# A change to a kernel

A Trainium2 kernel in Tile for eight cores. Each change is traced through the code before it is run; then its result is given, and at the end why.

## The inputs

From the reference program:

~~~python
D_MODEL = 1024
BATCH = 1
SEQ = 256
DEPTH = 1
DEC_BATCH = 1
DEC_SEQ = 256
PAST_LEN = 128
GRID_W = 64
NA_HEADS = 16
NA_HEAD_DIM = 64
NA_WIDTH = NA_HEADS * NA_HEAD_DIM
WIN_R = 8
WIN_C = 16
QCB = WIN_C
KCB = 2 * WIN_C
NCB = GRID_W // QCB
SSD_EXPAND = 2
D_INNER = SSD_EXPAND * D_MODEL
SSD_HEAD_DIM = 64
SSD_HEADS = D_INNER // SSD_HEAD_DIM
SSD_GROUPS = 8
SSD_STATE = 128
SSD_CONV = 5
SSD_CHUNK = 128
CONV_CH = D_INNER + 2 * SSD_GROUPS * SSD_STATE
MEM_TOKENS = 256
MEM_HEADS = 4
MEM_HEAD_DIM = 256
MEM_WIDTH = MEM_HEADS * MEM_HEAD_DIM
N_BRANCH = 3
D_FF = 2816
IN_SIZES = (NA_WIDTH, NA_WIDTH, NA_WIDTH, MEM_WIDTH, D_INNER, CONV_CH, 2 * SSD_HEADS, N_BRANCH * D_MODEL)
IN_WIDTH = 3 * NA_WIDTH + MEM_WIDTH + D_INNER + CONV_CH + 2 * SSD_HEADS + N_BRANCH * D_MODEL
RMS_EPS = 1e-6
NEG_INF = -1e30
kernel_name = 'hybrid_na_ssd_memory_encoder'
_first_inputs = setup_float32
_narrow_inputs = setup_float32
~~~

The reference program's inputs, by name, type and shape, before any split over the cores:

~~~text
x_prompt: bfloat16 [1, 256, 1024]
x_sample: bfloat16 [1, 256, 1024]
mem_prompt: bfloat16 [1, 256, 1024]
mem_sample: bfloat16 [1, 256, 1024]
ffn1_norm: bfloat16 [1, 1024]
ffn1_w_gate: bfloat16 [1, 1024, 2816]
ffn1_w_up: bfloat16 [1, 1024, 2816]
ffn1_w_down: bfloat16 [1, 2816, 1024]
mix_norm: bfloat16 [1, 1024]
w_in: bfloat16 [1, 1024, 13376]
na_q_norm: bfloat16 [1, 64]
na_k_norm: bfloat16 [1, 64]
na_rpb: bfloat16 [1, 16, 15, 31]
conv_w: bfloat16 [1, 5, 4096]
conv_b: bfloat16 [1, 4096]
dt_bias_f: bfloat16 [1, 32]
dt_bias_b: bfloat16 [1, 32]
a_log_f: bfloat16 [1, 32]
a_log_b: bfloat16 [1, 32]
ssd_d: bfloat16 [1, 32]
ssd_norm: bfloat16 [1, 2048]
mem_norm: bfloat16 [1, 1024]
w_mem_kv: bfloat16 [1, 1024, 2048]
mem_q_norm: bfloat16 [1, 256]
mem_k_norm: bfloat16 [1, 256]
w_br_na: bfloat16 [1, 1024, 1024]
w_br_ssd: bfloat16 [1, 2048, 1024]
w_br_mem: bfloat16 [1, 1024, 1024]
w_out: bfloat16 [1, 1024, 1024]
ffn2_norm: bfloat16 [1, 1024]
ffn2_w_gate: bfloat16 [1, 1024, 2816]
ffn2_w_up: bfloat16 [1, 1024, 2816]
ffn2_w_down: bfloat16 [1, 2816, 1024]
~~~

## The kernel

This version passes the check below. Parts that the changes do not touch are left out, as marked.

~~~python
import numpy as np
import concourse.bass as bass
import concourse.tile as tile
from concourse import mybir
BF = mybir.dt.bfloat16
F32 = mybir.dt.float32
F32R = mybir.dt.float32r
I32 = mybir.dt.int32
AF = mybir.ActivationFunctionType
ALU = mybir.AluOpType
AX = mybir.AxisListType
ALL = ("core_a", "core_b", "hbm")
G8 = [list(range(8))]
EPS = 1e-6
O_Q, O_K, O_V, O_QM, O_Z, O_XS, O_B, O_C, O_DT, O_G = (
    0, 1024, 2048, 3072, 4096, 6144, 8192, 9216, 10240, 10304)
MJ = (128, 128, 96)
def input_shard_spec():
    col = (None, None, ALL)
    return {
        "ffn1_w_gate": col, "ffn1_w_up": col, "ffn1_w_down": col,
        "ffn2_w_gate": col, "ffn2_w_up": col, "ffn2_w_down": col,
        "w_br_na": col, "w_br_ssd": col, "w_br_mem": col, "w_out": col,
        "mix_norm": (None, ALL), "ffn2_norm": (None, ALL), "ssd_norm": (None, ALL),
        "dt_bias_f": (None, ALL), "dt_bias_b": (None, ALL),
        "a_log_f": (None, ALL), "a_log_b": (None, ALL), "ssd_d": (None, ALL),
        "na_rpb": (None, ALL, None, None),
    }
def host_constants():
# ... lines 30 to 38 left out
    na = np.tile(na, (2, 4))
    flip = np.kron(np.eye(2), np.eye(64)[::-1]).astype(np.float32)
    return np.concatenate([ident, tri_f, one, tri_b, na, flip], 1).astype(mybir.dt.np(BF))
def kernel(tc: tile.TileContext, ins: dict, outs: list) -> None:
    nc = tc.nc
    V, S, PE, Q, GP = nc.vector, nc.scalar, nc.tensor, nc.sync, nc.gpsimd
# ... lines 45 to 49 left out
    with ExitStack() as es:
# ... lines 51 to 54 left out
        def W(shape, name, dt=BF):
            return wp.tile(shape, dt, name=name)
        def A(shape, name, dt=BF):
            return ap.tile(shape, dt, name=name)
        def T(s, shape, name, dt=BF, bufs=2, tag=None):
            tag = f"{tag or name}_{s}"
            return tp.tile(shape, dt, name=f"{name}_{s}", tag=tag, bufs=bufs)
        def K1(s, shape, name, dt=F32):
            return T(s, shape, name, dt, 4, "k1")
        def K2(s, shape, name, dt=F32):
            return T(s, shape, name, dt, 2, "k2")
        def KH(s, shape, name, dt=BF):
            return T(s, shape, name, dt, 4, "kh")
        def P(s, shape, name, dt=F32):
            return pm.tile(shape, dt, name=f"p_{name}{s}", tag=f"p{s}")
        with tc.block(name='main', schedule_with_timeline_sim=True):
            with ExitStack() as es2:
# ... lines 72 to 74 left out
                def after(d, other, why):
                    tc.add_manual_dep(d.ins, other.ins.name,
                                      mybir.DependencyInfo(mybir.DependencyClass.Sync, mybir.DependencyReason.DATA),
                                      reason=why)
                def ld(out, in_):
                    d = Q.dma_start(out=out, in_=in_)
                    if len(hist) >= 3:
                        after(d, hist[-3], "bounded load queue")
                    hist.append(d)
                    return d
                pending = []
                def later(out, in_):
                    pending.append((out, in_))
                def release(n, trigger=None):
                    for _ in range(min(n, len(pending))):
                        d = ld(*pending.pop(0))
                        if trigger is not None:
                            after(d, trigger, "exchange first")
                def bcast_row(row, n, parts=128):
                    return bass.AP(tensor=row.tensor, offset=row.offset, ap=[[0, parts], [1, n]])
# ... lines 95 to 99 left out
                def load_tok(src, s):
                    t = ap.tile([128, 2, 1024], BF, name=f"xt{s}", tag=f"xt{s}")
                    ld(t[:], src[0].rearrange("(a p) d -> p a d", p=128))
                    return t
                wg, wu, wd = [None, None], [None, None], [None, None]
                def bcast_row(row, n, parts=128):
                    return bass.AP(tensor=row.tensor, offset=row.offset, ap=[[0, parts], [1, n]])
# ... lines 107 to 111 left out
                def load_tok(src, s):
                    t = ap.tile([128, 2, 1024], BF, name=f"xt{s}", tag=f"xt{s}")
                    ld(t[:], src[0].rearrange("(a p) d -> p a d", p=128))
                    return t
                wg, wu, wd = [None, None], [None, None], [None, None]
                def load_gu(i, put=ld):
                    n = f"ffn{i + 1}_w_"
                    t = wp.tile([128, 6144], BF, name="wgu", tag="wgu")
                    wg[i] = t[:, 0:2816].rearrange("p (a f) -> p a f", a=8)
                    wu[i] = t[:, 2816:5632].rearrange("p (a f) -> p a f", a=8)
                    put(wg[i], ins[n + "gate"][0].rearrange("(a p) f -> p a f", p=128))
                    put(wu[i], ins[n + "up"][0].rearrange("(a p) f -> p a f", p=128))
                def load_d(i, put=ld):
                    wd[i] = wp.tile([128, 8, 3, 128], BF, name="wd", tag="wd")
                    w = ins[f"ffn{i + 1}_w_down"][0].rearrange("(r q) c -> q r c", r=8)
                    put(wd[i][:, :, 0:2, :], w[0:256].rearrange("(p j) r c -> p r j c", j=2))
                    put(wd[i][0:96, :, 2, :], w[256:352])
# ... lines 129 to 133 left out
                D = GP
# ... lines 135 to 159 left out
                for e in range(2):
                    D.dma_start(out=Dcol[64 * e:64 * e + 64, :],
                                in_=bass.AP(tensor=dsrc.tensor, offset=dsrc.offset + e, ap=[[0, 64], [2, 2]]))
                load_gu(0)
                xt[1] = load_tok(x_ins[1], 1)
                load_d(0)
                cst = T(1, [128, 768], "cst", BF, 1, "zs")
                ld(cst[:], consts[:, 128:896])
                xo = T(0, [128, 4, 128], "xo", BF, 1, "s_x1")
# ... lines 169 to 175 left out
                wdt = T(0, [128, 8, 64], "wdt", BF, 1, "s_x0")
                later(wch[:, :, 512:640], win[:, :, bass.ds(pid * 128 + O_B, 128)])
                later(wch[:, :, 640:768], win[:, :, bass.ds(pid * 128 + O_C, 128)])
                later(wch[:, :, 256:512], win[:, :, bass.ds(pid * 256 + O_XS, 256)])
                later(wdt[:], win[:, :, O_DT:O_DT + 64])
                for i, o in enumerate((O_Q, O_K, O_V)):
                    later(wtok[:, :, i * 128:(i + 1) * 128], win[:, :, bass.ds(pid * 128 + o, 128)])
                rpbt = T(0, [64, 2, 448], "rpbt", BF, 1, "zs")
                rsrc = ins["na_rpb"][0]
                for h in range(2):
                    Q.dma_start(out=rpbt[:, h, :].rearrange("p (r c) -> p r c", r=7),
                                in_=bass.AP(tensor=rsrc.tensor, offset=rsrc.offset + h * 465 + 4 * 31 - 48,
                                            ap=[[1, 64], [31, 7], [1, 64]]))
                later(wch[:, :, 0:256], win[:, :, bass.ds(pid * 256 + O_Z, 256)])
                memt = wp.tile([128, 6144], BF, name="memt", tag="wgu")
                mt = memt[:, 0:4096].rearrange("p (s a d) -> p s a d", s=2, a=2)
                um = memt[:, 4096:6144].rearrange("p (k t) -> p k t", k=8)
                for s in range(2):
                    later(mt[:, s], m_ins[s][0].rearrange("(a p) d -> p a d", p=128))
                wkv = wp.tile([128, 8, 512], BF, name="wkv", tag="wkv")
                wkv_in = ins["w_mem_kv"][0].rearrange("(a p) f -> p a f", p=128)
                later(wkv[:, :, 0:256], wkv_in[:, :, bass.ds(head * 256, 256)])
                later(wkv[:, :, 256:512], wkv_in[:, :, bass.ds(head * 256 + 1024, 256)])
                later(wqm[:], win[:, :, bass.ds(head * 256 + O_QM, 256)])
                for b in range(3):
                    later(wch[:, :, (6 + b) * 128:(7 + b) * 128], win[:, :, bass.ds(pid * 128 + O_G + 1024 * b, 128)])
                onec = W([128, 1], "onec")
                V.memset(onec[:], 1.0)
# ... lines 204 to 214 left out
                def gain_cols(i):
                    gps = P(0, [128, 16], "g", BF)
                    PE.transpose(gps[:, 0:8], nrow[0:8, :], idb[0:8, 0:8]) if i == 0 else \
                        PE.transpose(gps[:], nrow[:], idb[0:16, 0:16])
                    V.tensor_copy(gcol[:, 8 * i:8 * i + 8], gps[:, 8 * i:8 * i + 8])
# ... lines 220 to 223 left out
                def rsqrt(s, v, n, tag):
                    y = T(s, [128, n], "rs_y" + tag, F32)
                    a = T(s, [128, n], "rs_a" + tag, F32)
                    yi = y[:].bitcast(I32)
                    V.tensor_scalar(yi, v.bitcast(I32), 1, None, op0=ALU.logical_shift_right)
                    V.tensor_scalar(yi, yi, -1, 1597463007, op0=ALU.mult, op1=ALU.add)
                    for _ in range(2):
                        V.scalar_tensor_tensor(a[:], y[:], -0.5, y[:], op0=ALU.mult, op1=ALU.mult)
                        V.tensor_tensor(a[:], a[:], v, op=ALU.mult)
                        V.scalar_tensor_tensor(y[:], a[:], 1.5, y[:], op0=ALU.add, op1=ALU.mult)
                    return y
                def bcast_tok(s, r, name):
                    dgt = K1(s, [128, 2, 128], "diag", F32R)
                    for t in range(2):
                        V.tensor_scalar(dgt[:, t, :], idf, r[:, t:t + 1], None, op0=ALU.mult)
                    ps = P(s, [128, 256], name)
                    PE.matmul(ps[:], onef[:], dgt[:].rearrange("p t c -> p (t c)"), start=True, stop=True)
                    return ps
                def row_scale(s, v, tag):
                    r = rsqrt(s, v, 2, tag)
                    ps = bcast_tok(s, r, "rb")
                    rB = T(s, [128, 256], "rB", F32, 1)
                    S.copy(rB[:], ps[:])
                    return r, rB
                def both(x):
                    return x.unsqueeze(1).to_broadcast([x.shape[0], 2, 256])
                def gain_transpose(s, src, g0, dst):
                    for q in range(4):
                        ps = P(s, [128, 2, 256], "xT", BF)
                        for c in range(2):
                            for t in range(2):
                                k = 2 * q + c
                                PE.transpose(ps[:, c, 128 * t:128 * t + 128], src(t)[:, 128 * k:128 * k + 128], idb[:])
                        S.mul(dst[:, 2 * q, :], ps[:, 0, :], gcol[:, g0 + 2 * q:g0 + 2 * q + 1])
                        vi = V.tensor_scalar(dst[:, 2 * q + 1, :], ps[:, 1, :], gcol[:, g0 + 2 * q + 1:g0 + 2 * q + 2], None,
                                             op0=ALU.mult)
                    return vi.ins
                def token_var(s, src):
                    ssq = T(s, [128, 2], "n_ssq", F32)
                    j0 = K2(s, [128, 1024], "sqa", BF)
                    S.activation(j0[:], src(0), AF.Square, accum_out=ssq[:, 0:1])
                    j1 = K2(s, [128, 1024], "sqb", BF)
                    V.tensor_tensor_reduce(out=j1[:], in0=src(1), in1=src(1), scale=1.0, scalar=0.0,
                                           op0=ALU.mult, op1=ALU.add, accum_out=ssq[:, 1:2])
                    v = T(s, [128, 2], "n_v", F32)
                    V.tensor_scalar(v[:], ssq[:], 1.0 / 1024, EPS, op0=ALU.mult, op1=ALU.add)
                    return v
                RA = [A([128, 6144], f"RA{s}") for s in range(2)]
                OMt = A([128, 4096], "OMt")
                RBt = A([128, 2, 2080], "RBt")
                RB = [RBt[:, s, :] for s in range(2)]
                H = [RA[s][:, 0:6144].rearrange("p (r j f) -> p r j f", r=8, j=3) for s in range(2)]
                ON = [RA[s][:, 0:2048].rearrange("p (r f) -> p r f", r=8) for s in range(2)]
                OS = [RA[s][:, 2048:6144].rearrange("p (r j f) -> p r j f", r=8, j=2) for s in range(2)]
                OM = OMt[:].rearrange("p (r j f) -> p r j f", r=8, j=2)
                XR = [RB[s].rearrange("p (r f) -> p r f", r=8) for s in range(2)]
                XD = RBt[:].rearrange("p s (r f) -> p s r f", r=8)
                XE = [A([128, 2048], f"XE{s}") for s in range(2)]
                MR = [XE[s][:].rearrange("p (r f) -> p r f", r=8) for s in range(2)]
                OUTB = [RB[s][:, 0:2048].rearrange("p (r t f) -> p r t f", r=8, t=2) for s in range(2)]
                shared = [t[:] for t in RA + [RBt, OMt] + XE]
                cc = es2.enter_context(tc.collective(replica_groups=G8, shared_outs=shared, sems=26))
                semi = iter(cc.sems)
                def bcast(dst, src, pat="R p f -> S p R f", loads=0):
                    sem = next(semi)
                    inc = cc.remote_dma_broadcast_einops(dst, src, remote_sem=sem, repeat=pat)
                    trigger = cc.last_trigger
                    cc.wait_inc(sem, inc, acquire=[dst])
                    release(loads, trigger)
                xres = [A([128, 256], f"xres{s}", F32) for s in range(2)]
                def split_scaled(hi, lo, src, g):
                    S.mul(hi, src, g)
                    V.scalar_tensor_tensor(lo, src, g, hi, op0=ALU.mult, op1=ALU.subtract)
                def residual(s):
                    ps = P(s, [128, 256], "xo", BF)
                    for t in range(2):
                        PE.transpose(ps[:, 128 * t:128 * t + 128], xo[:, 2 * s + t, :], idb[:])
                    S.copy(xres[s][:], ps[:])
                def ffn_up(i, s, X, rB, loads=(0, 0, 0), mid=None):
                    hs = ap.tile([128, 3, 256], BF, name=f"hs{s}", tag=f"hs{s}")
                    for j in range(3):
                        m = MJ[j]
                        csl = slice(j, 256, 2) if j < 2 else slice(256, 352)
                        ps = P(s, [128, 2, 256], "up")
                        for q, w in enumerate((wg[i], wu[i])):
                            for k in range(8):
                                mi = PE.matmul(ps[0:m, q, :], w[:, k, csl], X[:, k, 0:256], start=k == 0, stop=k == 7)
                        if j == 0:
                            rB = rB()
                        gr = K2(s, [128, 2, 256], "f_gr")
                        V.tensor_tensor(gr[0:m], ps[0:m], both(rB[0:m]), op=ALU.mult)
                        th = KH(s, [128, 256], "f_th")
                        ai = S.activation(th[0:m], gr[0:m, 0, :], AF.Tanh, scale=0.5)
                        t2 = K1(s, [128, 256], "f_t2")
                        V.scalar_tensor_tensor(t2[0:m], th[0:m], 1.0, gr[0:m, 0, :], op0=ALU.add, op1=ALU.mult)
                        vi = V.tensor_tensor(hs[0:m, j, :], t2[0:m], gr[0:m, 1, :], op=ALU.mult)
                        bcast(H[s][0:m, :, j, :], hs[0:m, j, :], loads=loads[j])
                        if mid is not None and j == 1:
                            mid()
                        if j == 0:
                            first = mi.ins, ai.ins, vi.ins
                    return first, (mi.ins, ai.ins, vi.ins)
                def send_x(i, s, xf, g, loads=0):
                    xs_ = A([128, 260], f"xsend{i}{s}")
                    ai = S.mul(xs_[:, 0:256], xf[:], g)
                    sq = KH(s, [128, 256], "x_sq")
                    V.tensor_tensor(sq[:], xf[:], xf[:], op=ALU.mult)
                    ps = P(s, [128, 2], "xss")
                    for t in range(2):
                        PE.matmul(ps[:, t:t + 1], sq[:, 128 * t:128 * t + 128], onec[:], start=True, stop=True)
                    vi = V.tensor_copy(xs_[:, 256:260].bitcast(F32), ps[:])
                    bcast(XR[s].bitcast(I32), xs_[:].bitcast(I32), loads=loads)
                    return vi.ins, ai.ins
                def recv_norm(i, s):
                    X = XR[s]
                    v = T(s, [128, 2], "rn_v", F32)
                    V.tensor_reduce(v[:], X[:, :, 256:260].bitcast(F32).rearrange("p r t -> p t r"), op=ALU.add, axis=AX.X)
                    V.tensor_scalar(v[:], v[:], 1.0 / 1024, EPS, op0=ALU.mult, op1=ALU.add)
                    r, rB = row_scale(s, v[:], "x")
                    ev = evs[:, s, :]
                    if i == 0:
                        V.tensor_scalar(ev, v[:], EPS, None, op0=ALU.mult)
                    return X, r, rB, ev
                def ffn1_down(s):
                    ps = P(s, [128, 256], "dn")
                    n = 0
                    for j in range(3):
                        for r in range(8):
                            PE.matmul(ps[:], wd[0][0:MJ[j], r, j, :], H[s][0:MJ[j], r, j, :], start=n == 0, stop=n == 23)
                            n += 1
                    x1 = xres[s]
                    V.scalar_tensor_tensor(x1[:], ps[:], 0.25, xres[s][:], op0=ALU.mult, op1=ALU.add)
                    return x1
                evs = A([128, 2, 2], "evs", F32)
                kTm = A([128, 2, 2, 256], "kTm")
                vm = A([128, 2, 256], "vm")
                def mem_kv(s):
                    def src(t):
                        return mt[:, bass.ds(half, 1), t, :].rearrange("p o d -> p (o d)")
                    gain_transpose(s, src, 8, um)
                    v = token_var(s, src)
                    rm = rsqrt(s, v[:], 2, "n")
                    ev = T(s, [128, 2], "mk_ev", F32)
                    V.tensor_scalar(ev[:], v[:], EPS, None, op0=ALU.mult)
                    kn = K2(s, [128, 2, 256], "kn", F32)
                    ssq = T(s, [128, 2], "mk_s", F32)
                    pss = []
                    for t in range(2):
                        ps = P(s, [128, 512], "kv")
                        for k in range(8):
                            PE.matmul(ps[:], um[:, k, 128 * t:128 * t + 128], wkv[:, k, :], start=k == 0, stop=k == 7)
                        S.mul(vm[:, t, :], ps[:, 256:512], rm[:, t:t + 1])
                        junk = KH(s, [128, 256], "mk_j")
                        S.activation(junk[:], ps[:, 0:256], AF.Square, accum_out=ssq[:, t:t + 1])
                        pss.append(ps)
                    V.scalar_tensor_tensor(ssq[:], ssq[:], 1.0 / 256, ev[:], op0=ALU.mult, op1=ALU.add)
                    r = rsqrt(s, ssq[:], 2, "mk")
                    for t in range(2):
                        V.tensor_scalar(kn[:, t, :], pss[t][:, 0:256], r[:, t:t + 1], None, op0=ALU.mult)
                    pst = P(s, [128, 2, 256], "kT")
                    for t in range(2):
                        for j in range(2):
                            PE.transpose(pst[:, j, 128 * t:128 * t + 128], kn[:, t, 128 * j:128 * j + 128], idf)
                    for j in range(2):
                        split_scaled(kTm[:, j, 0, :], kTm[:, j, 1, :], pst[:, j, :], cols[:, 32 + j:33 + j])
                def load_branch():
                    wo = W([128, 8, 128], "wo")
                    wbr = wp.tile([128, 32, 128], BF, name="wkv", tag="wkv")
                    wbn, wbs = wbr[:, 0:8, :], wbr[:, 8:24, :]
                    wbm = wbr[:, 24:32, :].rearrange("p (h j) c -> p h j c", j=2)
                    later(wbn, ins["w_br_na"][0].rearrange("(k p) c -> p k c", p=128))
                    later(wbs, ins["w_br_ssd"][0].rearrange("(k p) c -> p k c", p=128))
                    later(wbm, ins["w_br_mem"][0].rearrange("(h p j) c -> p h j c", p=128, j=2))
                    later(wo[:], ins["w_out"][0].rearrange("(k p) c -> p k c", p=128))
                    return wo, wbn, wbs, wbm
                def mem_attn(s):
                    ps = P(s, [128, 2, 256], "mq")
                    for t in range(2):
                        for k in range(8):
                            PE.matmul(ps[:, t, :],
                                      XD[:, bass.ds(half, 1), k, 128 * t:128 * t + 128].rearrange("p o c -> p (o c)"),
                                      wqm[:, k, :], start=k == 0, stop=k == 7)
                    ssq = T(s, [128, 2], "mk_s", F32)
                    for t in range(2):
                        junk = KH(s, [128, 256], "mk_j")
                        S.activation(junk[:], ps[:, t, :], AF.Square, accum_out=ssq[:, t:t + 1])
                    eh = evs[:, bass.ds(half, 1), :].rearrange("p o c -> p (o c)")
                    V.scalar_tensor_tensor(ssq[:], ssq[:], 1.0 / 256, eh, op0=ALU.mult, op1=ALU.add)
                    r = rsqrt(s, ssq[:], 2, "mk")
                    qn = K2(s, [128, 2, 256], "m_qn")
                    for t in range(2):
                        V.tensor_scalar(qn[:, t, :], ps[:, t, :], r[:, t:t + 1], None, op0=ALU.mult)
                    pst = P(s, [128, 2, 256], "mqT")
                    for j in range(2):
                        for t in range(2):
                            PE.transpose(pst[:, j, 128 * t:128 * t + 128], qn[:, t, 128 * j:128 * j + 128], idf)
                    qT = K2(s, [128, 2, 2, 256], "mq_T", BF)
                    for j in range(2):
                        split_scaled(qT[:, j, 0, :], qT[:, j, 1, :], pst[:, j, :], gsc[:, 3 + j:4 + j])
                    ss = P(s, [128, 2, 256], "ms")
                    mx = T(s, [128, 2], "m_mx", F32)
                    l = T(s, [128, 2], "m_l", F32)
                    p = K1(s, [128, 2, 256], "m_p", BF)
                    for t in range(2):
                        n = 0
                        for a, b in ((0, 0), (1, 0), (0, 1)):
                            for j in range(2):
                                PE.matmul(ss[:, t, :], qT[:, j, a, 128 * t:128 * t + 128], kTm[:, j, b, :],
                                          start=n == 0, stop=n == 5)
                                n += 1
                    V.tensor_reduce(mx[:], ss[:], op=ALU.max, axis=AX.X, negate=True)
                    for t in range(2):
                        S.activation(p[:, t, :], ss[:, t, :], AF.Exp, bias=mx[:, t:t + 1], accum_out=l[:, t:t + 1])
                    V.reciprocal(l[:], l[:])
                    for t in range(2):
                        V.tensor_scalar(p[:, t, :], p[:, t, :], l[:, t:t + 1], None, op0=ALU.mult)
                    ppt = P(s, [128, 2, 256], "mpT", BF)
                    for t in range(2):
                        for u in range(2):
                            PE.transpose(ppt[:, u, 128 * t:128 * t + 128], p[:, t, 128 * u:128 * u + 128], idb[:])
                    pT = K1(s, [128, 2, 256], "m_pT", BF)
                    S.copy(pT[:], ppt[:])
                    po = P(s, [128, 2, 256], "mo")
                    for j in range(2):
                        for u in range(2):
                            PE.matmul(po[:, j, :], vm[:, u, j:256:2], pT[:, u, :], start=u == 0, stop=u == 1)
                    om = A([128, 2, 256], "om")
                    S.copy(om[:], po[:])
                    bcast(OM, om[:], "R p j f -> S p R j f")
                def tok_proj(s, X, rt, ev):
                    qkT = A([128, 2, 256], f"qkT{s}")
                    vt = A([128, 2, 128], f"vt{s}")
                    dtx = A([128, 2, 8], f"dtx{s}", F32)
                    ssq = T(s, [128, 2, 4], "qk_s", F32)
                    pss = []
                    for t in range(2):
                        ps = P(s, [128, 392], "tok")
                        for k in range(8):
                            PE.matmul(ps[:], X[:, k, 128 * t:128 * t + 128], wtok[:, k, :], start=k == 0, stop=k == 7)
                        V.scalar_tensor_tensor(dtx[:, t, :], ps[:, 384:392], rt[:, t:t + 1], dtbf[:], op0=ALU.mult, op1=ALU.add)
                        sq = K1(s, [128, 256], "qk_sq")
                        S.activation(sq[:], ps[:, 0:256], AF.Square)
                        S.mul(vt[:, t, :], ps[:, 256:384], rt[:, t:t + 1])
                        V.tensor_reduce(ssq[:, t, :], sq[:].rearrange("p (g c) -> p g c", g=4), op=ALU.add, axis=AX.X)
                        V.tensor_scalar(ssq[:, t, :], ssq[:, t, :], 1.0 / 64, ev[:, t:t + 1], op0=ALU.mult, op1=ALU.add)
                        pss.append(ps)
                    r = rsqrt(s, ssq[:].rearrange("p t g -> p (t g)"), 8, "qk")
                    qkn = K2(s, [128, 2, 256], "qkn", F32)
                    for t in range(2):
                        V.tensor_tensor(qkn[:, t, :].rearrange("p (g c) -> p g c", g=4),
                                        pss[t][:, 0:256].rearrange("p (g c) -> p g c", g=4),
                                        r[:, 4 * t:4 * t + 4].unsqueeze(2).to_broadcast([128, 4, 64]), op=ALU.mult)
                    pst = P(s, [128, 2, 256], "qkT")
                    for t in range(2):
                        for i in range(2):
                            PE.transpose(pst[:, i, 128 * t:128 * t + 128], qkn[:, t, 128 * i:128 * i + 128], idf)
                    S.mul(qkT[:, 0, :], pst[:, 0, :], gsc[:, 2:3])
                    S.mul(qkT[:, 1, :], pst[:, 1, :], gk_na)
                    return qkT, vt, dtx
                def na_attn(s, qkT, vt):
                    mx = T(s, [128, 4], "na_mx", F32)
                    nm = T(s, [128, 4], "na_nm", F32)
                    l = T(s, [128, 4], "na_l", F32)
                    ph = []
                    for h in range(2):
                        ps = P(s, [128, 2, 256], "nas")
                        hp = slice(64 * h, 64 * h + 64)
                        for qt in range(2):
                            PE.matmul(ps[:, qt, :], qkT[hp, 0, 128 * qt:128 * qt + 128], qkT[hp, 1, :], start=True, stop=True)
                        sc = K2(s, [128, 2, 256], "na_s", F32)
                        p = T(s, [128, 2, 256], "na_p")
                        for qt in range(2):
                            i = 2 * h + qt
                            V.tensor_tensor_reduce(out=sc[:, qt, :], in0=ps[:, qt, :], in1=nab[:, i, :], scale=1.0,
                                                   scalar=-1e30, op0=ALU.add, op1=ALU.max, accum_out=mx[:, i:i + 1])
                        V.tensor_scalar(nm[:, 2 * h:2 * h + 2], mx[:, 2 * h:2 * h + 2], -1.0, None, op0=ALU.mult)
                        for qt in range(2):
                            i = 2 * h + qt
                            S.activation(p[:, qt, :], sc[:, qt, :], AF.Exp, bias=nm[:, i:i + 1], accum_out=l[:, i:i + 1])
                        V.reciprocal(l[:, 2 * h:2 * h + 2], l[:, 2 * h:2 * h + 2])
                        for qt in range(2):
                            i = 2 * h + qt
                            V.tensor_scalar(p[:, qt, :], p[:, qt, :], l[:, i:i + 1], None, op0=ALU.mult)
                        ph.append(p)
                    po = P(s, [128, 256], "nao")
                    for h in range(2):
                        pst = P(s, [128, 2, 256], "npT", BF)
                        for kt in range(2):
                            for qt in range(2):
                                PE.transpose(pst[:, kt, 128 * qt:128 * qt + 128],
                                             ph[h][:, qt, 128 * kt:128 * kt + 128], idb[:])
                        pT = K1(s, [128, 2, 256], "na_pT", BF)
                        S.copy(pT[:], pst[:])
                        for kt in range(2):
                            PE.matmul(po[64 * h:64 * h + 64, :], vt[:, kt, 64 * h:64 * h + 64], pT[:, kt, :],
                                      start=kt == 0, stop=kt == 1)
                    on = A([128, 256], f"on{s}")
                    S.copy(on[:], po[:])
                    bcast(ON[s], on[:], loads=4 if s == 0 else 0)
                def ch_proj(s, X, c, out):
                    for k in range(8):
                        PE.matmul(out, wch[:, k, 128 * c:128 * c + 128], X[:, k, 0:256], start=k == 0, stop=k == 7)
                def conv_in(s, X, nrm):
                    xr = ap.tile([128, 4, 516], BF, name=f"xt{s}", tag=f"xt{s}")
                    raw, xc = xr[:, :, 0:260], xr[:, :, 260:516]
                    V.memset(raw[:, :, 0:2], 0.0)
                    V.memset(raw[:, :, 258:260], 0.0)
                    for c0 in (2, 0):
                        ps = P(s, [128, 2, 256], "cin")
                        for c in range(2):
                            ch_proj(s, X, 2 + c0 + c, ps[:, c, :])
                        if c0 == 2:
                            nrm = nrm()
                            rB = nrm[2]
                        V.tensor_tensor(raw[:, c0:c0 + 2, 2:258], ps[:], both(rB[:]), op=ALU.mult)
                        pc = P(s, [128, 2, 256], "conv")
                        for c in range(2):
                            for t in range(5):
                                PE.matmul(pc[:, c, :], dg[:, (c0 + c) * 5 + t, :], raw[:, c0 + c, t:t + 256],
                                          start=t == 0, stop=t == 4)
                        for c in range(2):
                            bcol = cwh[:, 20 + c0 + c:21 + c0 + c]
                            th = KH(s, [128, 256], "c_th")
                            S.activation(th[:], pc[:, c, :], AF.Tanh, bias=bcol)
                            y = K1(s, [128, 256], "c_y")
                            S.activation(y[:], pc[:, c, :], AF.Identity, bias=bcol)
                            V.scalar_tensor_tensor(xc[:, c0 + c, :], th[:], 1.0, y[:], op0=ALU.add, op1=ALU.mult)
                    return xc, nrm
                def ssd_dt(s, dtx):
                    z = T(s, [128, 2, 8], "s_z", F32, 1)
                    S.activation(z[:], dtx[:], AF.Abs)
                    S.activation(z[:], z[:], AF.Exp, scale=-1.0)
                    y = T(s, [128, 2, 8], "s_y", F32, 1)
                    w = T(s, [128, 2, 8], "s_w", F32, 1)
                    e = T(s, [128, 2, 8], "s_e", F32, 1)
                    V.scalar_tensor_tensor(y[:], z[:], -0.3069, z[:], op0=ALU.mult, op1=ALU.mult)
                    V.tensor_tensor(y[:], y[:], z[:], op=ALU.add)
                    V.tensor_scalar(w[:], z[:], 1.0, None, op0=ALU.add)
                    for _ in range(2):
                        S.activation(e[:], y[:], AF.Exp, scale=-1.0)
                        V.tensor_tensor(e[:], e[:], w[:], op=ALU.mult)
                        V.scalar_tensor_tensor(y[:], e[:], -1.0, y[:], op0=ALU.add, op1=ALU.add)
                    dt_ = T(s, [128, 2, 8], "s_dt", F32, 1)
                    V.scalar_tensor_tensor(dt_[:], dtx[:], 0.0, y[:], op0=ALU.max, op1=ALU.add)
                    dA = T(s, [128, 2, 8], "s_dA", F32, 1)
                    V.tensor_tensor(dA[:], dt_[:], nea[:].unsqueeze(1).to_broadcast([128, 2, 8]), op=ALU.mult)
                    dAr_ = T(s, [128, 2, 8], "s_dAr", F32R, 1)
                    V.tensor_copy(dAr_[:], dA[:])
                    return dt_, dA, dAr_[:].unsqueeze(3).to_broadcast([128, 2, 8, 128])
                def ssd_decay(s, dA, dAr):
                    E = [XE[s][:, 0:1536].rearrange("p (h c) -> p h c", h=4), T(s, [128, 4, 384], "s_E1", BF, 1)[:]]
                    for j2 in range(2):
                        sgs = []
                        for d in range(2):
                            sg = K2(s, [128, 2, 2, 128], "s_sg", F32R)
                            V.tensor_tensor(sg[:], strict[:, d, :].unsqueeze(1).unsqueeze(1).to_broadcast([128, 2, 2, 128]),
                                            dA[:, :, 4 * d + 2 * j2:4 * d + 2 * j2 + 2].unsqueeze(3).to_broadcast([128, 2, 2, 128]),
                                            op=ALU.mult)
                            sgs.append(sg)
                        for i in range(2):
                            j = 2 * j2 + i
                            sg = sgs[0]
                            pf = P(s, [128, 384], "sf")
                            PE.matmul(pf[:, 0:256], sg[:, 0, i, :], cumf, start=True, stop=False)
                            PE.matmul(pf[:, 128:256], dAr[:, 1, j, :], cumf[:, 0:128], start=False, stop=True)
                            PE.matmul(pf[:, 256:384], sg[:, 1, i, :], cumf[:, 0:128], start=True, stop=True)
                            S.activation(E[0][:, j, :], pf[:], AF.Exp)
                        for i in range(2):
                            j = 2 * j2 + i
                            h = 4 + j
                            sg = sgs[1]
                            pb = P(s, [128, 384], "sb")
                            PE.matmul(pb[:, 128:384], sg[:, 1, i, :], cumb, start=True, stop=False)
                            PE.matmul(pb[:, 128:256], dAr[:, 0, h, :], cumb[:, 128:256], start=False, stop=True)
                            PE.matmul(pb[:, 0:128], sg[:, 0, i, :], cumb[:, 128:256], start=True, stop=True)
                            S.activation(E[1][:, j, :], pb[:], AF.Exp)
                    return E
                def z_gate(s, X, rB):
                    pz = P(s, [128, 2, 256], "z")
                    for j in range(2):
                        ch_proj(s, X, j, pz[:, j, :])
                    gz = K2(s, [128, 2, 256], "gz")
                    V.tensor_tensor(gz[:], pz[:], both(rB[:]), op=ALU.mult)
                    th = T(s, [128, 2, 256], "z_th", BF, 1)
                    S.activation(th[:], gz[:], AF.Tanh, scale=0.5)
                    zs = T(s, [128, 2, 256], "zs", F32, 1)
                    V.scalar_tensor_tensor(zs[:], th[:], 1.0, gz[:], op0=ALU.add, op1=ALU.mult)
                    return zs
                def ssd(s, xc, dt_, E, zs):
                    pcb = P(s, [128, 2, 256], "cb")
                    for st in range(2):
                        PE.matmul(pcb[:, st, :], xc[:, 2, 128 * st:128 * st + 128], xc[:, 3, :], start=True, stop=True)
                    cbF = T(s, [128, 384], "s_cbF", BF, 1)
                    cbB = T(s, [128, 384], "s_cbB", BF, 1)
                    V.tensor_tensor(cbF[:, 0:256], pcb[:, 0, :], mf[:, 0:256], op=ALU.mult)
                    V.tensor_tensor(cbF[:, 256:384], pcb[:, 1, 128:256], mf[:, 256:384], op=ALU.mult)
                    V.tensor_tensor(cbB[:, 0:128], pcb[:, 0, 0:128], mb[:, 0:128], op=ALU.mult)
                    V.tensor_tensor(cbB[:, 128:384], pcb[:, 1, :], mb[:, 128:384], op=ALU.mult)
                    pxt = P(s, [128, 2, 256], "xk", BF)
                    for j in range(2):
                        for t in range(2):
                            PE.transpose(pxt[:, t, 128 * j:128 * j + 128], xc[:, j, 128 * t:128 * t + 128], idb[:])
                    xd = [T(s, [128, 2, 256], f"s_x{d}", BF, 1) for d in range(2)]
                    for d in range(2):
                        V.tensor_tensor(xd[d][:].rearrange("p t (h c) -> p t h c", h=4),
                                        pxt[:].rearrange("p t (h c) -> p t h c", h=4),
                                        dt_[:, :, 4 * d:4 * d + 4].unsqueeze(3).to_broadcast([128, 2, 4, 64]), op=ALU.mult)
                    yz = T(s, [128, 2, 256], "s_yz", BF, 1)
                    sq = T(s, [128, 2, 256], "s_sq", BF, 1)
                    for j in range(2):
                        for d, c in enumerate((cbF, cbB)):
                            V.tensor_tensor(E[d][:, 2 * j:2 * j + 2, :], E[d][:, 2 * j:2 * j + 2, :],
                                            c[:].unsqueeze(1).to_broadcast([128, 2, 384]), op=ALU.mult)
                        p = P(s, [128, 256], "sy")
                        for i in range(2):
                            h = 2 * j + i
                            o = p[64 * i:64 * i + 64, :]
                            hc = slice(64 * h, 64 * h + 64)
                            PE.matmul(o, xd[0][:, 0, hc], E[0][:, h, 0:256], start=True, stop=False)
                            PE.matmul(o, xd[1][:, 1, hc], E[1][:, h, 128:384], start=False, stop=False)
                            PE.matmul(o[:, 128:256], xd[0][:, 1, hc], E[0][:, h, 256:384], start=False, stop=False)
                            PE.matmul(o[:, 0:128], xd[1][:, 0, hc], E[1][:, h, 0:128], start=False, stop=True)
                        yd = K1(s, [128, 256], "s_yd")
                        V.scalar_tensor_tensor(yd[:], xc[:, j, :], Dcf[:, j:j + 1], p[:], op0=ALU.mult, op1=ALU.add)
                        V.tensor_tensor(yz[:, j, :], yd[:], zs[:, j, :], op=ALU.mult)
                        S.activation(sq[:, j, :], yz[:, j, :], AF.Square)
                    pss = P(s, [128, 2], "sss")
                    for t in range(2):
                        for j in range(2):
                            PE.matmul(pss[:, t:t + 1], sq[:, j, 128 * t:128 * t + 128], onec[:], start=j == 0, stop=j == 1)
                    v = T(s, [128, 2], "s_v", F32)
                    V.tensor_scalar(v[:], pss[:], 0.25 / 256, EPS, op0=ALU.mult, op1=ALU.add)
                    r = rsqrt(s, v[:], 2, "s")
                    rb = bcast_tok(s, r, "sr")
                    os_ = A([128, 2, 256], f"os{s}")
                    for j in range(2):
                        V.scalar_tensor_tensor(os_[:, j, :], yz[:, j, :], gsc[:, j:j + 1], rb[:], op0=ALU.mult, op1=ALU.mult)
                    bcast(OS[s], os_[:], "R p j f -> S p R j f", loads=4 if s else 0)
                def gates(s, X, rB):
                    gt = ap.tile([128, 3, 256], BF, name=f"gt{s}", tag=f"hs{s}")
                    for b in range(3):
                        ps = P(s, [128, 256], "gt")
                        ch_proj(s, X, 6 + b, ps[:])
                        gg = K1(s, [128, 256], "gg")
                        V.tensor_tensor(gg[:], ps[:], rB[:], op=ALU.mult)
                        S.activation(gt[:, b, :], gg[:], AF.Tanh, scale=0.5)
                    return gt
                def merge(s, gt, x1):
                    wo, wbn, wbs, wbm = wbranch
                    pn = P(s, [128, 256], "bn")
                    for r in range(8):
                        PE.matmul(pn[:], wbn[:, r, :], ON[s][:, r, :], start=r == 0, stop=r == 7)
                    ta = K1(s, [128, 256], "g_a")
                    V.scalar_tensor_tensor(ta[:], gt[:, 0, :], 1.0, pn[:], op0=ALU.add, op1=ALU.mult)
                    pme = P(s, [128, 256], "bm")
                    n = 0
                    for h in range(4):
                        for j in range(2):
                            PE.matmul(pme[:], wbm[:, h, j, :], OM[:, 2 * h + s, j, :], start=n == 0, stop=n == 7)
                            n += 1
                    tb = K1(s, [128, 256], "g_b")
                    V.scalar_tensor_tensor(tb[:], gt[:, 2, :], 1.0, pme[:], op0=ALU.add, op1=ALU.mult)
                    V.tensor_tensor(ta[:], ta[:], tb[:], op=ALU.add)
                    psd = P(s, [128, 256], "bs")
                    for k in range(16):
                        PE.matmul(psd[:], wbs[:, k, :], OS[s][:, k // 2, k % 2, :], start=k == 0, stop=k == 15)
                    tc_ = K1(s, [128, 256], "g_c")
                    V.scalar_tensor_tensor(tc_[:], gt[:, 1, :], 1.0, psd[:], op0=ALU.add, op1=ALU.mult)
                    mg = A([128, 256], f"mg{s}")
                    V.tensor_tensor(mg[:], ta[:], tc_[:], op=ALU.add)
                    bcast(MR[s], mg[:])
                def out_proj(s, x1):
                    wo = wbranch[0]
                    po = P(s, [128, 256], "wo")
                    for r in range(8):
                        PE.matmul(po[:], wo[:, r, :], MR[s][:, r, :], start=r == 0, stop=r == 7)
                    V.scalar_tensor_tensor(x1[:], po[:], 0.5, x1[:], op0=ALU.mult, op1=ALU.add)
                    return x1
                def x2_tok(s, x2):
                    ps = P(s, [128, 2, 128], "x2t")
                    for t in range(2):
                        PE.transpose(ps[:, t, :], x2[:, 128 * t:128 * t + 128], idf)
                    xk = A([128, 2, 128], f"x2t{s}", F32)
                    S.copy(xk[:], ps[:])
                    return xk
                def ffn2_down(s, x2t):
                    ob = A([128, 2, 128], f"ob{s}")
                    ps = P(s, [128, 2, 128], "dn2")
                    for t in range(2):
                        n = 0
                        for j in range(3):
                            for r in range(8):
                                PE.matmul(ps[:, t, :], H[s][0:MJ[j], r, j, 128 * t:128 * t + 128], wd[1][0:MJ[j], r, j, :],
                                          start=n == 0, stop=n == 23)
                                n += 1
                    V.scalar_tensor_tensor(ob[:], ps[:], 0.25, x2t[:], op0=ALU.mult, op1=ALU.add)
                    bcast(OUTB[s], ob[:], "R p j f -> S p R j f")
                    for t in range(2):
                        Q.dma_start(out=outs[s][0][128 * t:128 * t + 128, :].rearrange("p (r c) -> p r c", r=8),
                                    in_=OUTB[s][:, :, t, :])
                x1 = [None, None]
                sx = []
                def down_a():
                    x1[0] = ffn1_down(0)
                    sx.append(send_x(0, 0, x1[0], gcs[0], loads=2))
                gcs = []
                release(1)
                for s in range(2):
                    u0 = MR[s]
                    xsrc = lambda t, s=s: xt[s][:, t, :]
                    xe = gain_transpose(s, xsrc, 0, u0)
                    v = token_var(s, xsrc)
                    if s == 1:
                        with tc.issue_after(last[0]), tc.issue_after(xe):
# ... lines 738 to 749 left out
                            gcs.append(gmix)
                    first, last = ffn_up(0, s, u0, lambda s=s, v=v: row_scale(s, v[:], "n")[1], loads=(1, 1, 2) if s == 0 else (1, 1, 1),
                                         mid=down_a if s else None)
                with tc.issue_after(first[0]), tc.issue_after(first[1]), tc.issue_after(first[2]):
                    gain_cols(1)
# ... lines 755 to 776 left out
                with tc.issue_after(last[0]), tc.issue_after(sx[0][1]), tc.issue_after(sx[0][0]):
                    residual(1)
                    dg = W([128, 20, 128], "dg")
                    for ch in range(4):
                        for t in range(5):
                            col = (t * 2 + ch) if ch < 2 else (10 + 5 * (ch - 2) + t)
                            if ch < 2:
                                S.mul(dg[:, ch * 5 + t, :], idb[:], cwh[:, col:col + 1])
                            else:
                                V.tensor_scalar(dg[:, ch * 5 + t, :], idb[:], cwh[:, col:col + 1], None, op0=ALU.mult)
                    V.tensor_copy(wtok[:, :, 384:388], wdt[:, :, bass.ds(pid * 4, 4)])
                    V.tensor_copy(wtok[:, :, 388:392], wdt[:, :, bass.ds(pid * 4 + 32, 4)])
                    dtbf = W([128, 8], "dtbf", F32)
                    V.tensor_copy(dtbf[:], dtb[:])
                    nea = W([128, 8], "nea", F32)
                    S.activation(nea[:], alg[:], AF.Exp)
                    V.tensor_scalar(nea[:], nea[:], -1.0, None, op0=ALU.mult)
                    Dcf = W([128, 2], "Dcf", F32)
                    V.tensor_copy(Dcf[:], Dcol[:])
                x1[1] = ffn1_down(1)
                send_x(0, 1, x1[1], gmix, loads=2)
                release(4)
                wbranch = load_branch()
                gts = [None, None]
                st = [None, None]
                for s in range(2):
                    X = XR[s]
                    xc, (_, rt, rB, ev) = conv_in(s, X, lambda s=s: recv_norm(0, s))
                    qkT, vt, dtx = tok_proj(s, X, rt, ev)
                    dt_, dA, dAr = ssd_dt(s, dtx)
                    E = ssd_decay(s, dA, dAr)
                    zs = z_gate(s, X, rB)
                    na_attn(s, qkT, vt)
                    if s:
                        mem_kv(s)
                        mem_attn(s)
                        load_gu(1, later)
                        load_d(1, later)
                    ssd(s, xc, dt_, E, zs)
                    gts[s] = gates(s, X, rB)
                x2t = [None, None]
                for s in range(2):
                    merge(s, gts[s], x1[s])
                for s in range(2):
                    x2 = out_proj(s, x1[s])
                    send_x(1, s, x2, gf2)
                    x2t[s] = x2_tok(s, x2)
                for s in range(2):
                    ffn_up(1, s, XR[s], lambda s=s: recv_norm(1, s)[2])
                for s in range(2):
                    ffn2_down(s, x2t[s])
~~~

## The check

Each version is built for the chip and then run in the instruction-level simulator with its race detector on. The run must end, and the outputs must be finite and agree with the reference within bounds. A version can fail by a data race, a semaphore race, a deadlock, NaN or inf, wrong values, a read of memory that it has not written, or a refusal by the build. The simulator fills memory that was never written with NaN and refuses most reads of bytes that still belong to an earlier tile. Tile gives a tile its slot at its first write; tiles of one tag take their slots in the order in which the code first writes them, while other ready work may be reordered; a deadlock over slots is found when the kernel is built. The race detector takes semaphore waits and drains, with what follows from them, as order. Queue order serves between TensorE's matmuls and transposes, except in the row-tile case below; on another engine it does not order a compute instruction's write after an earlier compute instruction's read, whatever the distance. It also counts as data races, when nothing orders them, two engines on one PSUM bank and 32-partition quadrant, reads included; two matmuls from different row tiles of one tiling mode into one bank and quadrant; and two Pool instructions in which different Q7 cores both read or both write the same 16 partitions, the cores being counted from each operand's start partition. A wait on an engine's compute instruction covers its earlier compute instructions. Most reads of SBUF or PSUM bytes last written under another tensor's name are refused, padding included.

## Change 1, to the kernel above

~~~diff
--- before.py
+++ after.py
@@ -396,7 +396,7 @@
                     later(wbm, ins["w_br_mem"][0].rearrange("(h p j) c -> p h j c", p=128, j=2))
                     later(wo[:], ins["w_out"][0].rearrange("(k p) c -> p k c", p=128))
                     return wo, wbn, wbs, wbm
-                def mem_attn(s):
+                def mem_attn(s, loads):
                     ps = P(s, [128, 2, 256], "mq")
                     for t in range(2):
                         for k in range(8):
@@ -449,7 +449,7 @@
                             PE.matmul(po[:, j, :], vm[:, u, j:256:2], pT[:, u, :], start=u == 0, stop=u == 1)
                     om = A([128, 2, 256], "om")
                     S.copy(om[:], po[:])
-                    bcast(OM, om[:], "R p j f -> S p R j f")
+                    bcast(OM, om[:], "R p j f -> S p R j f", loads=loads)
                 def tok_proj(s, X, rt, ev):
                     qkT = A([128, 2, 256], f"qkT{s}")
                     vt = A([128, 2, 128], f"vt{s}")
@@ -480,7 +480,7 @@
                     S.mul(qkT[:, 0, :], pst[:, 0, :], gsc[:, 2:3])
                     S.mul(qkT[:, 1, :], pst[:, 1, :], gk_na)
                     return qkT, vt, dtx
-                def na_attn(s, qkT, vt):
+                def na_attn(s, qkT, vt, loads):
                     mx = T(s, [128, 4], "na_mx", F32)
                     nm = T(s, [128, 4], "na_nm", F32)
                     l = T(s, [128, 4], "na_l", F32)
@@ -519,7 +519,7 @@
                                       start=kt == 0, stop=kt == 1)
                     on = A([128, 256], f"on{s}")
                     S.copy(on[:], po[:])
-                    bcast(ON[s], on[:], loads=4 if s == 0 else 0)
+                    bcast(ON[s], on[:], loads=loads)
                 def ch_proj(s, X, c, out):
                     for k in range(8):
                         PE.matmul(out, wch[:, k, 128 * c:128 * c + 128], X[:, k, 0:256], start=k == 0, stop=k == 7)
@@ -609,7 +609,7 @@
                     zs = T(s, [128, 2, 256], "zs", F32, 1)
                     V.scalar_tensor_tensor(zs[:], th[:], 1.0, gz[:], op0=ALU.add, op1=ALU.mult)
                     return zs
-                def ssd(s, xc, dt_, E, zs):
+                def ssd(s, xc, dt_, E, zs, loads):
                     pcb = P(s, [128, 2, 256], "cb")
                     for st in range(2):
                         PE.matmul(pcb[:, st, :], xc[:, 2, 128 * st:128 * st + 128], xc[:, 3, :], start=True, stop=True)
@@ -658,7 +658,7 @@
                     os_ = A([128, 2, 256], f"os{s}")
                     for j in range(2):
                         V.scalar_tensor_tensor(os_[:, j, :], yz[:, j, :], gsc[:, j:j + 1], rb[:], op0=ALU.mult, op1=ALU.mult)
-                    bcast(OS[s], os_[:], "R p j f -> S p R j f", loads=4 if s else 0)
+                    bcast(OS[s], os_[:], "R p j f -> S p R j f", loads=loads)
                 def gates(s, X, rB):
                     gt = ap.tile([128, 3, 256], BF, name=f"gt{s}", tag=f"hs{s}")
                     for b in range(3):
@@ -797,31 +797,47 @@
                 send_x(0, 1, x1[1], gmix, loads=2)
                 release(4)
                 wbranch = load_branch()
-                gts = [None, None]
-                st = [None, None]
-                for s in range(2):
+                st = [{}, {}]
+                def front(s, nrm):
+                    d = st[s]
                     X = XR[s]
-                    xc, (_, rt, rB, ev) = conv_in(s, X, lambda s=s: recv_norm(0, s))
+                    xc, (_, rt, rB, ev) = conv_in(s, X, nrm)
                     qkT, vt, dtx = tok_proj(s, X, rt, ev)
-                    dt_, dA, dAr = ssd_dt(s, dtx)
-                    E = ssd_decay(s, dA, dAr)
-                    zs = z_gate(s, X, rB)
-                    na_attn(s, qkT, vt)
-                    if s:
-                        mem_kv(s)
-                        mem_attn(s)
-                        load_gu(1, later)
-                        load_d(1, later)
-                    ssd(s, xc, dt_, E, zs)
-                    gts[s] = gates(s, X, rB)
-                x2t = [None, None]
-                for s in range(2):
-                    merge(s, gts[s], x1[s])
-                for s in range(2):
+                    d.update(X=X, xc=xc, rB=rB, qkT=qkT, vt=vt)
+                    d["dt"], d["dA"], dAr = ssd_dt(s, dtx)
+                    d["E"] = ssd_decay(s, d["dA"], dAr)
+                def z_part(s):
+                    st[s]["zs"] = z_gate(s, st[s]["X"], st[s]["rB"])
+                def na_part(s, loads=0):
+                    na_attn(s, st[s]["qkT"], st[s]["vt"], loads)
+                def ssd_part(s, loads=0):
+                    ssd(s, st[s]["xc"], st[s]["dt"], st[s]["E"], st[s]["zs"], loads)
+                def gate_part(s):
+                    st[s]["gt"] = gates(s, st[s]["X"], st[s]["rB"])
+                def x2_part(s):
                     x2 = out_proj(s, x1[s])
                     send_x(1, s, x2, gf2)
-                    x2t[s] = x2_tok(s, x2)
-                for s in range(2):
-                    ffn_up(1, s, XR[s], lambda s=s: recv_norm(1, s)[2])
-                for s in range(2):
-                    ffn2_down(s, x2t[s])
+                    st[s]["x2t"] = x2_tok(s, x2)
+                front(0, lambda: recv_norm(0, 0))
+                z_part(0)
+                na_part(0, 4)
+                load_gu(1, later)
+                load_d(1, later)
+                ssd_part(0, 2)
+                mem_kv(1)
+                nrm1 = recv_norm(0, 1)
+                mem_attn(1, 2)
+                gate_part(0)
+                front(1, lambda: nrm1)
+                merge(0, st[0]["gt"], x1[0])
+                z_part(1)
+                na_part(1)
+                x2_part(0)
+                ssd_part(1)
+                gate_part(1)
+                ffn_up(1, 0, XR[0], lambda: recv_norm(1, 0)[2])
+                merge(1, st[1]["gt"], x1[1])
+                x2_part(1)
+                ffn2_down(0, st[0]["x2t"])
+                ffn_up(1, 1, XR[1], lambda: recv_norm(1, 1)[2])
+                ffn2_down(1, st[1]["x2t"])
~~~

### Trace

1. The hunks, in order.
 - `mem_attn`, `na_attn` and `ssd` gain a `loads` argument, passed to `bcast(OM…)`, `bcast(ON[s]…)` and `bcast(OS[s]…)`.
 - The per-`s` loop becomes `front`, `z_part`, `na_part`, `ssd_part`, `gate_part`, `x2_part`, with state in `st[s]`.
 - The new sequence interleaves the streams. It touches RA, RBt, OMt, XE, tags `wgu`, `wd`, `wkv`, `hs`, `xt`, `zs`, `rB`, `k1`, `k2`, `p0`, `p1`, the load list and the collective semaphores.

2. Python names. `front` unpacks `xc, (_, rt, rB, ev)`. `conv_in` calls `nrm = nrm()` once, at `c0 == 2`, and takes `nrm[2]`. `recv_norm` returns `X, r, rB, ev`, so `lambda: nrm1` has the right shape. `d.update` stores X, xc, rB, qkT, vt; `dt`, `dA`, `E`, `zs`, `gt`, `x2t` are each stored before their reader is called. All three changed signatures have matching calls.

3. The load list. Printed `later` calls before `release(4)`: 4 (B, C, XS, wdt), 3 (q, k, v), z, 2 for mt, 2 for wkv, wqm, 3 gates, 16 in all. Releases: 1, then 1+1+2, then 1+1+1 plus 2 in `down_a`, then 2, then 4: 16. Some lines are left out, but the printed counts balance. `load_branch` appends wbn, wbs, wbm, wo. `na_part(0, 4)` takes those four. `load_gu(1, later)` and `load_d(1, later)` then append four; `ssd_part(0, 2)` takes gate and up, `mem_attn(1, 2)` takes both wd pieces. Every load is issued before `ffn_up(1, 0…)` or `ffn2_down(0…)` reads its tile, under the tile's own name.

4. Tag `wgu`. Does the new tile overwrite `memt` before `mem_kv(1)` reads it? The gate load is now written ahead of `mem_kv(1)`, which still reads `mt` and writes and reads `um`, both views of `memt`. The pool's `bufs` is not shown; take the tight case of one slot. The new tile gets its slot at its first write, which needs the release of `memt`, and a tile's release depends on all its accessors, those in `mem_kv(1)` included. So the gate load is held until the `um` matmuls, `token_var` and `gain_transpose` are done. `memt` itself obtained its slot through the `mt` loads. No overwrite follows.

5. Can that wait close a circle? Loads in order: wbn, wbs, wbm, wo, gate, up, wd a, wd b. Each waits for `hist[-3]` and its trigger: gate for wbs and the OS[0] trigger; wbn for the release of `wkv`, also last read in `mem_kv(1)`. `mem_kv(1)` needs `mt`, `wkv`, `gcol`, `cols` and slots of stream 1; it needs none of the eight loads, nor a result of `ssd_part(0)`. `merge(0)` needs wbr, reached after `mem_kv(1)`. `mem_attn(1)` needs wqm, from an earlier load. wd a waits for the third load before it, wo, and for OM's trigger; neither needs wd. The old `wd` was last read in `ffn1_down(1)`. The graph runs forward only.

6. Values feeding `mem_attn(1)`. It reads `evs[:, bass.ds(half, 1), :]` and `XD[:, bass.ds(half, 1)…]`, so either stream may be chosen. `recv_norm(0, 0)` runs in `front(0)`; `nrm1 = recv_norm(0, 1)` stands on the line before `mem_attn(1, 2)`. Both rows of `evs` are written first, and both XR arrivals are acquired in the earlier `send_x`. `kTm` and `vm` come from `mem_kv(1)`, before it.

7. Life of `nrm1`. `rB_1` has one buffer. It is written in `recv_norm(0, 1)` and read by `conv_in`, `z_gate` and `gates` of stream 1; the next `rB_1` is in `ffn_up(1, 1…)`, after all of these. `rt` sits in `rs_yx_1`, with two buffers and no intervening allocation: `mem_attn` uses suffix `mk`, `tok_proj` uses `qk`. `rB_0` is last read in `gate_part(0)`, and its next tile is in `ffn_up(1, 0…)`. No slot is asked for while a later line must still read its predecessor.

8. Other tags. `gt0` is read in `merge(0)` before `hs0` of `ffn_up(1, 0…)`; `gt1` in `merge(1)` before `hs1`. `k1`, `k2`, `kh` tiles stay within one function call; `merge` holds ta, tb, tc_ of four. PSUM tags belong to one stream each, and no function leaves a PSUM tile live at return. `zs_1`, `s_E1_1`, `s_dt_1` are each allocated once in stage 2.

9. Shared receive regions, aliases of larger tiles.
 - XE[0]: E[0] of stream 0 until `ssd_part(0)`, then MR[0] from `merge(0)`. `front(1)` in between writes XE[1] only. XE[1] is read through `ssd_part(1)` and received in `merge(1)`, later.
 - RA[0]: ON[0], OS[0] are read in `merge(0)`; H[0] is rewritten in `ffn_up(1, 0…)`, later. RA[1] likewise: `merge(1)` comes before `ffn_up(1, 1…)`.
 - RBt row 0: `send_x(1, 0…)` in `x2_part(0)` overwrites XR[0]. Its readers `conv_in`, `tok_proj`, `z_gate`, `mem_attn`, `gates` of stream 0 all stand earlier, `gate_part(0)` among them. Row 1 is overwritten in `x2_part(1)`, after `gate_part(1)`.
 - OUTB[0], first 2048 columns of row 0, arrives in `ffn2_down(0)`, after `ffn_up(1, 0…)` and its `recv_norm` read row 0. `ffn_up(1, 1…)` reads row 1 only.

10. Remote side. Could a faster core write XR[0] on a slower one that still runs `gates(0)`? Each `bcast` goes through the collective with `acquire=[dst]`. On each core the dst write is traced after all local readers listed in step 9, and a peer's `send_x(1, 0…)` needs MR[0], to which each core adds its part in `merge(0)` only after its `gates(0)`. All cores trace the same text; `pid`, `half` and `head` alter addresses only, so the broadcast sequence matches.

11. Semaphores. `bcast` takes a fresh one by `next(semi)`: FFN1 6, send_x 2, ON 2, OS 2, OM 1, MR 2, send_x 2, FFN2 6, OUTB 2: 25 of 26. None is shared by two broadcasts, so the new order lets no increment meet another wait.

12. Arithmetic and banks. No instruction changes its operands. PSUM groups keep their start flags and tiles; two live tiles do not share a bank, as the Trainium skill requires between engines on one bank and quadrant.

13. Weighing. The riskiest new access is the gate/up load into the `wgu` slot, written ahead of `mem_kv(1)`; the release of `memt`, which depends on all its accessors, holds it back, and `mem_kv(1)` needs nothing from it. Second is the reuse of XR[0] by `x2_part(0)`, closed by `gate_part(0)` and `mem_attn(1, 2)` standing earlier. What remains is a slot cycle through the timeline schedule or unseen pool sizes; no printed line shows one. The forecast is a pass.

Verdict before the run: it passes the check (chance of passing: 85 in 100).

### Result

The version passed the check.

## Why change 1 passed

A near version read memory that it had not written, or went out of bounds:

~~~text
concourse.bass_interp.WorkerFailure: Worker process crashed during simulation: 2 (exit code 1), 4 (exit code 1), 6 (exit code 1), 8 (exit code 1)
Worker 2 raised RuntimeError: Attempt to read data for sbuf tensor evs_206 (id: 41) accessed memory that's uninitialized
(The other workers' errors are in this exception's `raised`, and on stderr.)
~~~

From that version to this one:

~~~diff
--- before.py
+++ after.py
@@ -799,8 +799,8 @@
                 wbranch = load_branch()
                 st = [{}, {}]
-                def front(s):
+                def front(s, nrm):
                     d = st[s]
                     X = XR[s]
-                    xc, (_, rt, rB, ev) = conv_in(s, X, lambda: recv_norm(0, s))
+                    xc, (_, rt, rB, ev) = conv_in(s, X, nrm)
                     qkT, vt, dtx = tok_proj(s, X, rt, ev)
                     d.update(X=X, xc=xc, rB=rB, qkT=qkT, vt=vt)
@@ -819,5 +819,5 @@
                     send_x(1, s, x2, gf2)
                     st[s]["x2t"] = x2_tok(s, x2)
-                front(0)
+                front(0, lambda: recv_norm(0, 0))
                 z_part(0)
                 na_part(0, 4)
@@ -826,7 +826,8 @@
                 ssd_part(0, 2)
                 mem_kv(1)
+                nrm1 = recv_norm(0, 1)
                 mem_attn(1, 2)
                 gate_part(0)
-                front(1)
+                front(1, lambda: nrm1)
                 merge(0, st[0]["gt"], x1[0])
                 z_part(1)
~~~

The riskiest place is the read of `evs` in `mem_attn`, not the early weight loads. The line `eh = evs[:, bass.ds(half, 1), :]` picks a stream by `half`, which differs between cores, while `mem_attn` itself is always called with stream 1's scratch tags. So a core may need the `evs` row of stream 1 inside a call that now stands ahead of `front(1, …)`. That row is written in one place only, `V.tensor_scalar(ev, v[:], EPS, None, op0=ALU.mult)` inside `recv_norm` when `i == 0`.

In the near version `recv_norm(0, s)` ran only as the lambda inside `conv_in`, hence for stream 1 inside `front(1)`, after `mem_attn(1, 2)`. Workers 2, 4, 6 and 8 stopped; worker 2's message says `evs_206` was read uninitialized. That half of the cores failed fits an index that depends on the core; which value of `half` they had is likely 1, but the lines that set it are left out.

Here `nrm1 = recv_norm(0, 1)` stands before `mem_attn(1, 2)`, and `front(1, lambda: nrm1)` hands the same result on. Tile takes dependencies in the order traced, so the read now has a writer to wait for. In the kernel before the change, `conv_in` of stream 1 preceded `mem_attn` in the same trip.

The trace in hindsight. Step 6 decided it: it named the `half`-indexed read of `evs` and the line `nrm1 = recv_norm(0, 1)` that writes the row first. Step 13 nonetheless ranked the `wgu` load as riskiest; the near version's run points at `evs`.

Step 8 is false in "no function leaves a PSUM tile live at return": `gain_transpose` and others do release theirs, but `bcast_tok` returns `ps` to its caller, which reads it afterwards.

The counts recompute: 16 pending loads released as 1+4+3+2+2+4, and 25 of 26 semaphores. Steps 4 and 5 assumed one slot because the pool sizes are left out, and step 3 rested on printed `later` calls only. The pass settles the slot-cycle doubt.

To carry over. When work is moved ahead of another stream's start, check each read whose index is set at run time (here `evs` by `half`): every row it may select needs its writer traced before it.
